# A change to a kernel

A Trainium2 kernel in Tile. Each change is traced through the code before it is run; then its result is given, and at the end why.

## The inputs

From the reference program:

~~~python
D_MODEL = 2048
BATCH = 1
SEQ = 256
DEPTH = 2
D_MIX = D_MODEL
HEAD_DIM = 128
D_ATTN = D_MIX // 2
D_GMLP = D_MIX - D_ATTN
N_HEADS = D_ATTN // HEAD_DIM
GMLP_GROUP = 128
N_GMLP_GROUPS = D_GMLP // GMLP_GROUP
CHUNK = 128
DILATED_PATTERNS = ((128, 1), (512, 4), (2048, 16))
BLK = 64
ROPE_THETA = 10000.0
D_FF = -(-(8 * D_MODEL) // (3 * 256)) * 256
D_IN = 3 * D_ATTN + 2 * D_GMLP
EPS = 1e-6
NEG = -1e30
kernel_name = "hybrid_dilated_attn_gmlp_encoder"
_drawn_inputs = setup_inputs
def setup_inputs(seed: int = 0) -> dict:
    key = jax.random.key(seed)
    ks = jax.random.split(key, 14)
    f32 = jnp.float32
    nrm = lambda k, shape, scale: jax.random.normal(k, shape, f32) * scale
    gain = lambda k, shape: 1.0 + 0.02 * jax.random.normal(k, shape, f32)
    return {
        "x": jax.random.normal(ks[0], (BATCH, SEQ, D_MODEL), f32),
        "norm1_g": gain(ks[1], (DEPTH, D_MODEL)),
        "w_in": nrm(ks[2], (DEPTH, D_MODEL, D_IN), D_MODEL ** -0.5),
        "gmlp_ln_g": gain(ks[3], (DEPTH, D_GMLP)),
        "w_spatial": nrm(ks[4], (DEPTH, N_GMLP_GROUPS, CHUNK, CHUNK), CHUNK ** -0.5),
        "b_spatial": gain(ks[5], (DEPTH, N_GMLP_GROUPS, CHUNK)),
        "mix_norm_attn_g": gain(ks[6], (DEPTH, D_ATTN)),
        "mix_norm_gmlp_g": gain(ks[7], (DEPTH, D_GMLP)),
        "w_out": nrm(ks[8], (DEPTH, D_MIX, D_MODEL), D_MIX ** -0.5),
        "norm2_g": gain(ks[9], (DEPTH, D_MODEL)),
        "w_gate": nrm(ks[10], (DEPTH, D_MODEL, D_FF), D_MODEL ** -0.5),
        "w_up": nrm(ks[11], (DEPTH, D_MODEL, D_FF), D_MODEL ** -0.5),
        "w_down": nrm(ks[12], (DEPTH, D_FF, D_MODEL), D_FF ** -0.5),
        "final_g": gain(ks[13], (D_MODEL,)),
    }
def setup_inputs(seed=0):
    import zlib
    import numpy as np
    out = dict(_drawn_inputs(seed))
    spreads = {}
    factors = {'gmlp_ln_g': 5.87,
     'b_spatial': 5.575,
     'mix_norm_attn_g': 3.695,
     'mix_norm_gmlp_g': 3.834,
     'norm2_g': 3.74,
     'final_g': 2.786}
    for name, (base, spread) in spreads.items():
        noise = np.random.default_rng([zlib.crc32(name.encode()), seed]).standard_normal(out[name].shape)
        drawn = base * np.exp(spread * noise) if base else spread * noise
        out[name] = __import__('jax').numpy.asarray(drawn.astype(out[name].dtype))
    for name, factor in factors.items():
        out[name] = (out[name] * factor).astype(out[name].dtype)
    return out
~~~

## The kernel

This version passes the check below.

~~~python
from contextlib import ExitStack
import concourse.bass as bass
import concourse.tile as tile
from concourse import mybir
from concourse._compat import with_exitstack
from concourse.masks import make_identity
F32 = mybir.dt.float32
F32R = mybir.dt.float32r
AF = mybir.ActivationFunctionType
ALU = mybir.AluOpType
AX = mybir.AxisListType
P = 128
D = 2048
SEQ = 256
DEPTH = 2
NT = SEQ // P
HD = 128
NH = 8
DA = NH * HD
DG = D - DA
NG = DG // P
DFF = 5632
DIN = 3 * DA + 2 * DG
NB = 512
KD = D // P
EPS = 1e-6
NEG = -1e30
SCALE = HD ** -0.5
KR = 4
GC = 2 * KD + 2 * 8
FF_PARTS = (6, 5)
CH = 1024
KCH = {"tok": 2, "feat": 4}
LA_DMA = 2
LA_SPLIT = 3
START = 2
WARM = 4
TAIL = 3
TERMS = ((0, 0), (0, 1), (1, 0))
W_IN = (("q", 0, 0), ("k", 2, 0), ("v", 4, 0), ("q", 1, 1), ("k", 3, 1), ("v", 5, 1),
        ("gv", 8, 0), ("gv", 9, 1), ("u", 6, 0), ("u", 7, 1))
def _units():
    for l in range(DEPTH):
        for what, blk, half in W_IN:
            yield l, "w_in", "tok", 0, KD, blk * NB, what, half
        for what, row, kt in (("oa", 0, NH), ("og", DA, NG)):
            for m in range(KD // 2):
                yield l, "w_out", "feat", row, kt, m * 2 * P, what, m
        j0 = 0
        for i, nj in enumerate(FF_PARTS):
            for m in range(2 * j0, 2 * (j0 + nj)):
                yield l, "w_gate", "feat", 0, KD, m * 2 * P, "gate", m
                yield l, "w_up", "feat", 0, KD, m * 2 * P, "up", m
            form, width = ("feat", 2 * P) if l + 1 < DEPTH else ("tok", NB)
            for m in range(D // width):
                yield l, "w_down", form, j0 * NB, nj * KR, m * width, f"down{i}", m
            j0 += nj
@with_exitstack
def encoder_kernel(ctx: ExitStack, tc: tile.TileContext, x, w, ws, lng, cols, fg, cs, msk, out):
    nc = tc.nc
    PSUM = bass.MemoryType.PSUM
    cpool = ctx.enter_context(tc.tile_pool(name="const", bufs=1))
    xpool = ctx.enter_context(tc.tile_pool(name="x", bufs=5))
    hpool = ctx.enter_context(tc.tile_pool(name="h", bufs=4))
    mpool = ctx.enter_context(tc.tile_pool(name="mf", bufs=6))
    rawp = ctx.enter_context(tc.tile_pool(name="raw", bufs=3))
    hip = ctx.enter_context(tc.tile_pool(name="hi", bufs=4))
    lop = ctx.enter_context(tc.tile_pool(name="lo", bufs=4))
    s4p = ctx.enter_context(tc.tile_pool(name="s4", bufs=4))
    s2p = ctx.enter_context(tc.tile_pool(name="s2", bufs=2))
    smp = ctx.enter_context(tc.tile_pool(name="small", bufs=4))
    mmp = ctx.enter_context(tc.tile_pool(name="mm", bufs=2, space=PSUM))
    sdp = ctx.enter_context(tc.tile_pool(name="sd", bufs=4, space=PSUM))
    ctx.enter_context(tc.manual_schedule())
    ident = cpool.tile([P, P], F32, name="ident")
    make_identity(nc, ident)
    ones = cpool.tile([P, P], F32, name="ones")
    nc.vector.memset(ones, 1.0)
    mhalf = cpool.tile([P, 1], F32, name="mhalf")
    nc.vector.memset(mhalf, -0.5)
    early = cpool.tile([P, 1], F32, name="early")
    nc.scalar.activation(out=early, in_=ones[:, :1], func=AF.Copy)
    warm = sdp.tile([P, P], F32, tag="sd", name="warm")
    for _ in range(WARM):
        nc.tensor.matmul(warm, lhsT=ident, rhs=ident, start=True, stop=True)
    xt = [xpool.tile([P, KR, SEQ], F32, tag="x", name=f"xt_{b}") for b in range(KD // KR)]
    colt = cpool.tile([P, DEPTH * (GC + NG)], F32, name="colt")
    cst = cpool.tile([P, NT, 2, HD], F32, name="cst")
    mskt = cpool.tile([P, NT, SEQ], F32, name="mskt")
    csr = cpool.tile([P, NT, 2, HD], F32, name="csr")
    def load_x(k0, k1):
        b = k0 // KR
        nc.sync.dma_start(out=xt[b][:, k0 - b * KR:k1 - b * KR, :], in_=x[:, k0:k1, :])
    def xpair(m):
        return xt[m // 2][:, 2 * (m % 2):2 * (m % 2) + 2, :]
    def gcol(l, which, k):
        return colt[:, l * GC + {"n1": 0, "a": KD, "g": KD + 8, "n2": KD + 16}[which] + k:][:, 0:1]
    def bcol(l, g):
        c = DEPTH * GC + l * NG + g
        return colt[:, c:c + 1]
    tasks = []
    state = {"slot": 0, "seq": 0}
    def spawn(gen, delay=0, cost=1):
        state["seq"] += 1
        tasks.append([state["slot"] + delay, state["seq"], gen, cost])
    def step(task):
        try:
            n = next(task[2])
            task[0] = state["slot"] + (n or 0)
        except StopIteration:
            tasks.remove(task)
    def run_side(limit=2):
        done = 0
        for task in sorted(tasks, key=lambda z: z[1]):
            if done >= limit:
                break
            if task[0] <= state["slot"]:
                step(task)
                done += task[3]
    def force(cond):
        while not cond():
            assert tasks, "nothing left to run"
            step(min(tasks, key=lambda z: (z[0], z[1])))
    class KTiles:
        def __init__(self, pool, tag, name):
            self.t = pool.tile([P, KR, 2, SEQ], F32R, tag=tag, name=name)
            self.ready = [False] * KR
        def part(self, hl, k, t):
            return self.t[:, k, hl, t * P:(t + 1) * P]
    def put_split(kt, k, src, g):
        hi = kt.t[:, k, 0, :]
        nc.scalar.activation(out=hi, in_=src, func=AF.Copy, scale=g)
        nc.vector.scalar_tensor_tensor(
            out=kt.t[:, k, 1, :], in0=src, scalar=g, in1=hi.bitcast(F32), op0=ALU.mult, op1=ALU.subtract
        )
        kt.ready[k] = True
    def put_split2(kt, k, src):
        hi = kt.t[:, k:k + 2, 0, :]
        nc.scalar.activation(out=hi, in_=src, func=AF.Copy)
        nc.vector.tensor_tensor(out=kt.t[:, k:k + 2, 1, :], in0=src, in1=hi.bitcast(F32), op=ALU.subtract)
        kt.ready[k] = kt.ready[k + 1] = True
    def split_evac(dst, src):
        hi, lo = (dst[:, i].rearrange("p a b -> p (a b)") for i in range(2))
        nc.scalar.activation(out=hi, in_=src, func=AF.Copy)
        nc.vector.tensor_tensor(out=lo, in0=src, in1=hi.bitcast(F32), op=ALU.subtract)
    def transposes(src, k, name):
        ps = sdp.tile([P, 2, NT, P], F32, tag="sd", name=name)
        for j in range(2):
            for t in range(NT):
                nc.tensor.transpose(ps[:, j, t, :], src[:, t, (k + j) * P:(k + j + 1) * P], ident)
        return ps
    def rstd_of(ss, n, name):
        r = smp.tile([P, NT], F32, tag="rstd", name=f"rstd_{name}", bufs=4)
        nc.vector.tensor_scalar(out=r, in0=ss, scalar1=1.0 / n, scalar2=EPS, op0=ALU.mult, op1=ALU.add)
        nc.gpsimd.tensor_tensor(out=r, in0=r, in1=mhalf.to_broadcast([P, NT]), op=ALU.pow)
        return r
    def rstd_over_features(sq, n, name):
        ps = sdp.tile([P, NT], F32, tag="sd", name=f"ss_{name}")
        for t in range(NT):
            nc.tensor.matmul(
                ps[:, t:t + 1], lhsT=sq[:, t * P:(t + 1) * P], rhs=ones[:, :1], start=True, stop=True
            )
        return rstd_of(ps, n, name)
    def to_row(r, name):
        diag = s2p.tile([P, NT, P], F32, tag="sm", name=f"diag_{name}")
        for t in range(NT):
            nc.vector.tensor_scalar(out=diag[:, t, :], in0=ident, scalar1=r[:, t:t + 1], scalar2=None, op0=ALU.mult)
        yield 1
        ps = sdp.tile([P, SEQ], F32, tag="sd", name=f"row_{name}")
        nc.tensor.matmul(ps, lhsT=ones, rhs=diag.rearrange("p t q -> p (t q)"), start=True, stop=True)
        row = smp.tile([P, SEQ], F32, tag="rb", name=f"rb_{name}", bufs=1)
        nc.scalar.activation(out=row, in_=ps, func=AF.Copy)
        return row
    class Norm:
        def __init__(self, l, which):
            self.l, self.which = l, which
            self.acc = s2p.tile([P, 2, SEQ], F32, tag="acc", name=f"acc_{which}_{l}", bufs=1)
            self.blocks = [None] * (KD // KR)
            self.n = 0
            self.rstd = None
        def put(self, m):
            l, w = self.l, self.which
            b, k = divmod(2 * m, KR)
            if self.blocks[b] is None:
                self.blocks[b] = KTiles(hpool, "h", f"h_{w}_{l}_{b}")
            for j in range(2):
                put_split(self.blocks[b], k + j, xt[b][:, k + j, :], gcol(l, w, 2 * m + j))
        def square(self, m):
            assert m == self.n
            if m == 0:
                nc.scalar.activation(out=self.acc, in_=xpair(m), func=AF.Square)
            else:
                sq = s2p.tile([P, 2, SEQ], F32, tag="junk", name=f"sq_{self.which}_{self.l}_{m}", bufs=1)
                nc.scalar.activation(out=sq, in_=xpair(m), func=AF.Square)
                nc.gpsimd.tensor_tensor(out=self.acc, in0=self.acc, in1=sq, op=ALU.add)
            self.n += 1
        def finish(self):
            name = f"{self.which}_{self.l}"
            a0 = self.acc[:, 0, :]
            nc.vector.tensor_tensor(out=a0, in0=a0, in1=self.acc[:, 1, :], op=ALU.add)
            yield 1
            r = rstd_over_features(a0, D, name)
            if self.which == "n2":
                yield 1
                r = yield from to_row(r, name)
            self.rstd = r
        def pair(self, m):
            self.square(m)
            yield 1
            self.put(m)
            if self.n == KD // 2:
                yield from self.finish()
        def early(self, m, wait):
            self.put(m)
            yield wait
            self.square(m)
            if self.n == KD // 2:
                yield 1
                yield from self.finish()
        def scale(self, t):
            force(lambda: self.rstd is not None)
            return self.rstd[:, t:t + 1]
        def row(self):
            force(lambda: self.rstd is not None)
            return self.rstd
        def lhs(self, k):
            force(lambda: self.blocks[k // KR] is not None and self.blocks[k // KR].ready[k % KR])
            return self.blocks[k // KR], k % KR
    class Mixer:
        def __init__(self, l, norm):
            self.l, self.norm = l, norm
            self.qk = {}
            self.done_heads = 0
            self.a = [None, None]
            self.g = [None, None]
            self.s2 = s2p.tile([P, SEQ], F32, tag="s2a", name=f"s2a_{l}", bufs=1)
            self.o = None
            self.ssg = smp.tile([P, NT, 2], F32, tag="ssg", name=f"ssg_{l}")
            self.v = [None, None]
            self.u = [None, None]
            self.gv = None
            self.csr = False
            self.gv_ready = False
        def load(self):
            l = self.l
            self.lng = s4p.tile([P, DG], F32, tag="s4", name=f"lng_{l}")
            self.ws = s4p.tile([P, NG, P], F32, tag="s4", name=f"ws_{l}")
            nc.sync.dma_start(out=self.ws, in_=ws[l])
            nc.sync.dma_start(out=self.lng, in_=lng[l:l + 1, :].to_broadcast([P, DG]))
            yield 0
        def rope(self, name, half, ps):
            if not self.csr:
                while self.norm.rstd is None:
                    yield 1
                for t in range(NT):
                    nc.vector.tensor_scalar(
                        out=csr[:, t], in0=cst[:, t], scalar1=self.norm.scale(t), scalar2=None, op0=ALU.mult
                    )
                self.csr = True
            dst = s4p.tile([P, NT, NB], F32, tag="s4", name=f"{name}n_{self.l}_{half}")
            for t in range(NT):
                src = ps[:, t].rearrange("p (h d) -> p h d", d=HD)
                a = dst[:, t, :].rearrange("p (h d) -> p h d", d=HD)
                b = s2p.tile([P, 4, HD], F32, tag="junk", name=f"rb_{name}_{self.l}_{half}_{t}", bufs=1)
                cos = csr[:, t:t + 1, 0, :].to_broadcast([P, 4, HD])
                h2 = HD // 2
                sn = csr[:, t:t + 1, 1, :]
                nc.vector.tensor_tensor(out=a, in0=src, in1=cos, op=ALU.mult)
                nc.vector.tensor_tensor(
                    out=b[:, :, :h2], in0=src[:, :, h2:], in1=sn[:, :, :h2].to_broadcast([P, 4, h2]), op=ALU.mult
                )
                nc.vector.tensor_tensor(
                    out=b[:, :, h2:], in0=src[:, :, :h2], in1=sn[:, :, h2:].to_broadcast([P, 4, h2]), op=ALU.mult
                )
                nc.vector.tensor_tensor(
                    out=dst[:, t, :], in0=dst[:, t, :], in1=b.rearrange("p h d -> p (h d)"), op=ALU.add
                )
                yield 1
            self.qk[name, half] = dst
            if name == "k":
                for h in range(4):
                    spawn(self.head(half * 4 + h), delay=2, cost=2)
        def value(self, half, ps):
            v = mpool.tile([P, 2, NT, NB], F32R, tag="mf", name=f"v_{self.l}_{half}")
            if half == 0:
                self.o = mpool.tile([P, NH, SEQ], F32, tag="mf", name=f"o_{self.l}")
            for t in range(NT):
                nc.scalar.activation(out=v[:, 0, t, :], in_=ps[:, t], func=AF.Copy, scale=self.norm.scale(t))
                nc.vector.scalar_tensor_tensor(
                    out=v[:, 1, t, :], in0=ps[:, t], scalar=self.norm.scale(t), in1=v[:, 0, t, :].bitcast(F32),
                    op0=ALU.mult, op1=ALU.subtract,
                )
            self.v[half] = v
        def head(self, h):
            l = self.l
            half, hh = divmod(h, 4)
            q, k = self.qk["q", half], self.qk["k", half]
            ps = sdp.tile([P, 2, NT, P], F32, tag="sd", name=f"qkp_{l}_{h}")
            for i, src in enumerate((q, k)):
                for t in range(NT):
                    nc.tensor.transpose(ps[:, i, t, :], src[:, t, hh * HD:(hh + 1) * HD], ident)
            qkT = s2p.tile([P, 2, 2, SEQ], F32R, tag="qkT", name=f"qkT_{l}_{h}")
            split_evac(qkT, ps.rearrange("p a t q -> p (a t q)"))
            yield 2
            sp = sdp.tile([P, NT, SEQ], F32, tag="sd", name=f"sp_{l}_{h}")
            for t in range(NT):
                for n, (a, b) in enumerate(TERMS):
                    nc.tensor.matmul(
                        sp[:, t, :], lhsT=qkT[:, a, 0, t * P:(t + 1) * P], rhs=qkT[:, b, 1, :],
                        start=(n == 0), stop=(n == len(TERMS) - 1),
                    )
            sm = s2p.tile([P, NT, SEQ], F32, tag="sm", name=f"sm_{l}_{h}")
            nc.vector.scalar_tensor_tensor(
                out=sm.rearrange("p t k -> p (t k)"), in0=sp.rearrange("p t k -> p (t k)"), scalar=SCALE,
                in1=mskt.rearrange("p t k -> p (t k)"), op0=ALU.mult, op1=ALU.add,
            )
            mx = smp.tile([P, NT], F32, tag="mx", name=f"mx_{l}_{h}")
            nc.vector.tensor_reduce(out=mx, in_=sm, axis=AX.X, op=ALU.max, negate=True)
            den = smp.tile([P, NT], F32, tag="den", name=f"den_{l}_{h}")
            for t in range(NT):
                nc.scalar.activation(
                    out=sm[:, t, :], in_=sm[:, t, :], func=AF.Exp, bias=mx[:, t:t + 1], accum_out=den[:, t:t + 1]
                )
            rden = smp.tile([P, NT], F32, tag="rden", name=f"rden_{l}_{h}")
            nc.vector.reciprocal(out=rden, in_=den)
            for t in range(NT):
                nc.vector.tensor_scalar(
                    out=sm[:, t, :], in0=sm[:, t, :], scalar1=rden[:, t:t + 1], scalar2=None, op0=ALU.mult
                )
            yield 3
            pt = sdp.tile([P, NT, NT, P], F32, tag="sd", name=f"ptp_{l}_{h}")
            for c in range(NT):
                for t in range(NT):
                    nc.tensor.transpose(pt[:, c, t, :], sm[:, t, c * P:(c + 1) * P], ident)
            pT = s2p.tile([P, 2, NT, SEQ], F32R, tag="pT", name=f"pT_{l}_{h}")
            split_evac(pT, pt.rearrange("p c t q -> p (c t q)"))
            yield 2
            while self.v[half] is None:
                yield 1
            v = self.v[half]
            op = sdp.tile([P, SEQ], F32, tag="sd", name=f"op_{l}_{h}")
            for c in range(NT):
                for n, (a, b) in enumerate(TERMS):
                    nc.tensor.matmul(
                        op, lhsT=v[:, a, c, hh * HD:(hh + 1) * HD], rhs=pT[:, b, c, :],
                        start=(c == 0 and n == 0), stop=(c == NT - 1 and n == len(TERMS) - 1),
                    )
            nc.scalar.activation(out=self.o[:, h, :], in_=op, func=AF.Copy, scale=gcol(l, "a", h))
            if self.done_heads == 0:
                nc.scalar.activation(out=self.s2, in_=op, func=AF.Square)
            else:
                sq = s2p.tile([P, SEQ], F32, tag="junk", name=f"sqa_{l}_{h}", bufs=1)
                nc.scalar.activation(out=sq, in_=op, func=AF.Square)
                nc.vector.tensor_tensor(out=self.s2, in0=self.s2, in1=sq, op=ALU.add)
            self.done_heads += 1
            if self.done_heads == NH:
                yield 2
                r = rstd_over_features(self.s2, DA, f"a_{l}")
                yield 1
                r = yield from to_row(r, f"a_{l}")
                for b in range(2):
                    self.a[b] = KTiles(mpool, "mf", f"a_{l}_{b}")
                    for k in range(0, KR, 2):
                        yield 1
                        src = self.o[:, b * KR + k:b * KR + k + 2, :]
                        nc.vector.tensor_tensor(
                            out=src, in0=src, in1=r.rearrange("p (a t) -> p a t", a=1).to_broadcast([P, 2, SEQ]), op=ALU.mult
                        )
                        put_split2(self.a[b], k, src)
        def gate_v(self, half, ps):
            if self.gv is None:
                self.gv = mpool.tile([P, NT, DG], F32, tag="mf", name=f"gv_{self.l}")
                self.bn = smp.tile([P, NT, 2, 6], F32, tag="bn", name=f"bn_{self.l}", bufs=1)
            for t in range(NT):
                dst = self.gv[:, t, half * NB:(half + 1) * NB]
                nc.scalar.activation(out=dst, in_=ps[:, t], func=AF.Gelu, scale=self.norm.scale(t))
                nc.vector.bn_stats(out=self.bn[:, t, half, :], in_=dst)
            if half == 1:
                spawn(self.layernorm())
        def layernorm(self):
            l = self.l
            mv = smp.tile([P, NT, 2], F32, tag="mv", name=f"mv_{l}", bufs=1)
            for t in range(NT):
                nc.vector.bn_aggr(out=mv[:, t, :], in_=self.bn[:, t])
            ve = smp.tile([P, NT], F32, tag="ve", name=f"ve_{l}", bufs=1)
            nc.vector.tensor_scalar(out=ve, in0=mv[:, :, 1], scalar1=EPS, scalar2=None, op0=ALU.add)
            r = smp.tile([P, NT], F32, tag="lnr", name=f"lnr_{l}", bufs=1)
            nc.gpsimd.tensor_tensor(out=r, in0=ve, in1=mhalf.to_broadcast([P, NT]), op=ALU.pow)
            yield 1
            for t in range(NT):
                nc.vector.tensor_scalar(
                    out=self.gv[:, t, :], in0=self.gv[:, t, :], scalar1=mv[:, t, 0:1], scalar2=r[:, t:t + 1],
                    op0=ALU.subtract, op1=ALU.mult,
                )
                nc.vector.tensor_tensor(out=self.gv[:, t, :], in0=self.gv[:, t, :], in1=self.lng, op=ALU.mult)
                yield 1
            yield 1
            self.gv_ready = True
        def gate_u(self, half, ps):
            u = s4p.tile([P, NT, NB], F32, tag="s4", name=f"u_{self.l}_{half}")
            for t in range(NT):
                nc.scalar.activation(out=u[:, t, :], in_=ps[:, t], func=AF.Gelu, scale=self.norm.scale(t))
            spawn(self.gating(half, u))
        def gating(self, half, u):
            l = self.l
            while not self.gv_ready:
                yield 1
            for g0 in (0, 2):
                mp = sdp.tile([P, 2, NT, P], F32, tag="sd", name=f"mix_{l}_{half}_{g0}")
                for j in range(2):
                    g = half * 4 + g0 + j
                    nc.tensor.matmul(
                        mp[:, j], lhsT=self.ws[:, g, :], rhs=self.gv[:, :, g * P:(g + 1) * P], start=True, stop=True
                    )
                for j in range(2):
                    g = half * 4 + g0 + j
                    uu = u[:, :, (g0 + j) * P:(g0 + j + 1) * P]
                    nc.vector.scalar_tensor_tensor(
                        out=uu, in0=mp[:, j], scalar=bcol(l, g), in1=uu, op0=ALU.add, op1=ALU.mult
                    )
                yield 1
            for t in range(NT):
                junk = s2p.tile([P, NB], F32, tag="junk", name=f"junkg_{l}_{half}_{t}", bufs=1)
                nc.scalar.activation(out=junk, in_=u[:, t, :], func=AF.Square, accum_out=self.ssg[:, t, half:half + 1])
            self.u[half] = u
            if half == 0:
                return
            tot = smp.tile([P, NT], F32, tag="totg", name=f"totg_{l}")
            nc.vector.tensor_tensor(out=tot, in0=self.ssg[:, :, 0], in1=self.ssg[:, :, 1], op=ALU.add)
            r = rstd_of(tot, DG, f"g_{l}")
            yield 1
            for b, u in enumerate(self.u):
                for t in range(NT):
                    nc.scalar.activation(out=u[:, t, :], in_=u[:, t, :], func=AF.Copy, scale=r[:, t:t + 1])
                yield 2
                kt = KTiles(mpool, "mf", f"g_{l}_{b}")
                self.g[b] = kt
                for k in (0, 2):
                    ps = transposes(u, k, f"tpg_{l}_{b}_{k}")
                    yield 1
                    for j in range(2):
                        put_split(kt, k + j, ps[:, j].rearrange("p t q -> p (t q)"), gcol(l, "g", b * KR + k + j))
        def lhs_a(self, k):
            force(lambda: self.a[k // KR] is not None and self.a[k // KR].ready[k % KR])
            return self.a[k // KR], k % KR
        def lhs_g(self, k):
            force(lambda: self.g[k // KR] is not None and self.g[k // KR].ready[k % KR])
            return self.g[k // KR], k % KR
    def add_halves(m, ps):
        xb = xpair(m)
        for i in range(2):
            nc.vector.tensor_tensor(out=xb, in0=ps[:, :, i * SEQ:(i + 1) * SEQ], in1=xb, op=ALU.add)
    class Ffn:
        def __init__(self, l, norm):
            self.l, self.norm = l, norm
            self.blocks = {}
            self.nat = None
        def scaled(self, what, m, ps):
            t = s4p.tile([P, 2, 2, SEQ], F32, tag="s4", name=f"{what}_{self.l}_{m}")
            rb = self.norm.row().rearrange("p (a t) -> p a t", a=1).to_broadcast([P, 4, SEQ])
            nc.vector.tensor_tensor(
                out=t.rearrange("p f a t -> p (f a) t"), in0=ps.rearrange("p f (a t) -> p (f a) t", a=2), in1=rb,
                op=ALU.mult,
            )
            return t
        def gate(self, m, ps):
            t = self.scaled("gt", m, ps)
            sil = s2p.tile([P, 2, SEQ], F32, tag="sm", name=f"sil_{self.l}_{m}")
            nc.vector.tensor_tensor(out=sil, in0=t[:, :, 0, :], in1=t[:, :, 1, :], op=ALU.add)
            nc.scalar.activation(out=sil, in_=sil, func=AF.Silu)
            self.sil = sil
        def up(self, m, ps):
            t = self.scaled("up", m, ps)
            ff = t[:, :, 0, :]
            nc.vector.tensor_tensor(out=ff, in0=ff, in1=t[:, :, 1, :], op=ALU.add)
            nc.vector.tensor_tensor(out=ff, in0=ff, in1=self.sil, op=ALU.mult)
            j, k = divmod(2 * m, KR)
            if j not in self.blocks:
                self.blocks[j] = KTiles(mpool, "mf", f"ff_{self.l}_{j}")
            put_split2(self.blocks[j], k, ff)
        def lhs(self, k):
            j = k // KR
            force(lambda: j in self.blocks and self.blocks[j].ready[k % KR])
            return self.blocks[j], k % KR
        def turn(self):
            self.nat = []
            for b in range(D // NB):
                nat = xpool.tile([P, NT, NB], F32, tag="x", name=f"xn_{b}")
                for t in range(NT):
                    ps = sdp.tile([P, KR, P], F32, tag="sd", name=f"tpx_{b}_{t}")
                    for k in range(KR):
                        nc.tensor.transpose(ps[:, k, :], xt[b][:, k, t * P:(t + 1) * P], ident)
                    yield 1
                    nc.scalar.activation(out=nat[:, t, :], in_=ps.rearrange("p k d -> p (k d)"), func=AF.Copy)
                self.nat.append(nat)
                yield 1
        def down(self, n, ps, ts=range(NT)):
            force(lambda: self.nat is not None and len(self.nat) > n)
            for t in ts:
                xb = self.nat[n][:, t, :]
                nc.vector.tensor_tensor(out=xb, in0=ps[:, t], in1=xb, op=ALU.add)
    class Final:
        def __init__(self, nat):
            self.nat = nat
            self.ss = smp.tile([P, NT, D // NB], F32, tag="ssx", name="ss_f", bufs=1)
            self.fg = hpool.tile([P, D], F32, tag="h", name="fg")
            nc.sync.dma_start(out=self.fg, in_=fg.to_broadcast([P, D]))
            self.pre = smp.tile([P, NT], F32, tag="pre", name="pre_f", bufs=1)
        def square(self, b, t):
            junk = s2p.tile([P, NB], F32, tag="junk", name=f"junk_f_{b}_{t}", bufs=1)
            nc.scalar.activation(
                out=junk, in_=self.nat[b][:, t, :], func=AF.Square, accum_out=self.ss[:, t, b:b + 1]
            )
        def block(self, b):
            for t in range(NT):
                self.square(b, t)
            for t in range(NT):
                xb = self.nat[b][:, t, :]
                nc.vector.tensor_tensor(out=xb, in0=xb, in1=self.fg[:, b * NB:(b + 1) * NB], op=ALU.mult)
            if b == D // NB - 2:
                tot = smp.tile([P, NT], F32, tag="tot", name="tot_f", bufs=1)
                nc.vector.tensor_reduce(out=tot, in_=self.ss[:, :, :b + 1], axis=AX.X, op=ALU.add)
                nc.vector.tensor_scalar(
                    out=self.pre, in0=tot, scalar1=1.0 / D, scalar2=EPS, op0=ALU.mult, op1=ALU.add
                )
            yield 0
        def last(self, t):
            n = D // NB - 1
            self.square(n, t)
            ms = smp.tile([P, 1], F32, tag="msf", name=f"ms_f_{t}", bufs=2)
            nc.vector.tensor_scalar(
                out=ms, in0=self.ss[:, t, n:n + 1], scalar1=1.0 / D, scalar2=self.pre[:, t:t + 1],
                op0=ALU.mult, op1=ALU.add,
            )
            r = smp.tile([P, 1], F32, tag="rf", name=f"r_f_{t}", bufs=2)
            nc.gpsimd.tensor_tensor(out=r, in0=ms, in1=mhalf, op=ALU.pow)
            for b in range(n + 1):
                sl = slice(b * NB, (b + 1) * NB)
                xb = self.nat[b][:, t, :]
                if b == n:
                    nc.vector.scalar_tensor_tensor(
                        out=xb, in0=xb, scalar=r, in1=self.fg[:, sl], op0=ALU.mult, op1=ALU.mult
                    )
                elif b == 1:
                    nc.scalar.activation(out=xb, in_=xb, func=AF.Copy, scale=r)
                else:
                    nc.vector.tensor_scalar(out=xb, in0=xb, scalar1=r, scalar2=None, op0=ALU.mult)
                nc.sync.dma_start(out=out[t * P:(t + 1) * P, sl], in_=xb)
    norms, mixers, ffns = {}, {}, {}
    final = None
    last_part = f"down{len(FF_PARTS) - 1}"
    def before(l, what, idx):
        nonlocal final
        if (what, idx) == ("q", 0):
            mixers[l] = Mixer(l, norms["n1", l])
        elif (what, idx) == ("gv", 0):
            spawn(mixers[l].load())
        elif (what, idx) == ("og", 0):
            norms["n2", l] = Norm(l, "n2")
        elif (what, idx) == ("gate", 0):
            ffns[l] = Ffn(l, norms["n2", l])
            if l + 1 == DEPTH:
                spawn(ffns[l].turn(), delay=8)
        elif (what, idx) == (last_part, 0):
            if l + 1 < DEPTH:
                norms["n1", l + 1] = Norm(l + 1, "n1")
            else:
                final = Final(ffns[l].nat)
    def lhs(l, what, idx, k):
        if what == "oa":
            return mixers[l].lhs_a(k)
        if what == "og":
            return mixers[l].lhs_g(k)
        if what in ("gate", "up"):
            return norms["n2", l].lhs(k)
        if what.startswith("down"):
            return ffns[l].lhs(sum(FF_PARTS[:int(what[4:])]) * KR + k)
        return norms["n1", l].lhs(k)
    def done(l, what, idx, ps, ts=range(NT)):
        if what in ("q", "k"):
            spawn(mixers[l].rope(what, idx, ps))
        elif what == "v":
            mixers[l].value(idx, ps)
        elif what == "gv":
            mixers[l].gate_v(idx, ps)
        elif what == "u":
            mixers[l].gate_u(idx, ps)
        elif what in ("oa", "og"):
            add_halves(idx, ps)
            if what == "og":
                spawn(norms["n2", l].pair(idx), delay=1)
        elif what == "gate":
            ffns[l].gate(idx, ps)
        elif what == "up":
            ffns[l].up(idx, ps)
        elif l + 1 < DEPTH:
            add_halves(idx, ps)
            if what == last_part:
                spawn(norms["n1", l + 1].pair(idx), delay=1)
        else:
            ffns[l].down(idx, ps, ts)
            if what == last_part:
                if idx < D // NB - 1:
                    spawn(final.block(idx), delay=2)
                else:
                    for t in ts:
                        final.last(t)
    units = list(_units())
    chunks = [(u, k) for u, un in enumerate(units) for k in range(0, un[4], KCH[un[2]])]
    raw_t, hl_t = {}, {}
    pos = {"dma": 0, "split": 0}
    def dma_to(i):
        while pos["dma"] <= min(i, len(chunks) // 2 - 1):
            r = pos["dma"]
            t = rawp.tile([P, 2, CH], F32, tag="raw", name=f"raw_{r}")
            if r < START:
                for c in range(2):
                    nc.sync.dma_start(out=t[:, c], in_=w[r, :, c])
                    if r == 0 and c == 0:
                        load_x(2, KR)
            else:
                nc.sync.dma_start(out=t, in_=w[r])
            raw_t[r] = t
            pos["dma"] += 1
    def split_to(i):
        while pos["split"] <= min(i, len(chunks) - 1):
            c = pos["split"]
            src = raw_t[c // 2][:, c % 2]
            hi = hip.tile([P, CH], F32R, tag="hi", name=f"hi_{c}")
            lo = lop.tile([P, CH], F32R, tag="lo", name=f"lo_{c}")
            pieces = 2 if c == 0 else 1
            for p in range(pieces):
                sl = slice(p * CH // pieces, (p + 1) * CH // pieces)
                nc.scalar.activation(out=hi[:, sl], in_=src[:, sl], func=AF.Copy)
                nc.vector.tensor_tensor(out=lo[:, sl], in0=src[:, sl], in1=hi[:, sl].bitcast(F32), op=ALU.subtract)
            kc = KCH[units[chunks[c][0]][2]]
            hl_t[c] = tuple(z.rearrange("p (k n) -> p k n", k=kc) for z in (hi, lo))
            if c % 2:
                del raw_t[c // 2]
            pos["split"] += 1
    norms["n1", 0] = Norm(0, "n1")
    load_x(0, 2)
    nc.sync.dma_start(out=colt, in_=cols)
    for b in range(KD // KR):
        dma_to(b)
        if b + 1 < KD // KR:
            load_x((b + 1) * KR, (b + 2) * KR)
    nc.sync.dma_start(out=cst, in_=cs)
    nc.sync.dma_start(out=mskt, in_=msk)
    first = [norms["n1", 0].early(m, 5) for m in range(KD // 2)]
    next(first[0])
    split_to(0)
    next(first[1])
    for m, gen in enumerate(first):
        spawn(gen, delay=m + 3 if m < 2 else m - 2)
    ps, ready = None, []
    for i, (u, k0) in enumerate(chunks):
        state["slot"] = i
        l, _, form, _, kt, _, what, idx = units[u]
        dma_to(i // 2 + LA_DMA)
        split_to(i + min(LA_SPLIT, 1 + i // 2))
        if k0 == 0:
            before(l, what, idx)
            ps = mmp.tile([P, 2, NB], F32, tag="mm", name=f"mm_{u}")
        acts = [lhs(l, what, idx, k0 + j) for j in range(KCH[form])]
        ready.append((k0, acts, hl_t.pop(i)))
        if i + 1 < len(chunks) and i >= len(chunks) - TAIL:
            continue
        for t in range(2):
            for k1, acts, wt in ready:
                for j, (a, ka) in enumerate(acts):
                    k = k1 + j
                    if form == "tok":
                        for n, (hl, wl) in enumerate(TERMS):
                            nc.tensor.matmul(
                                ps[:, t], lhsT=a.part(hl, ka, t), rhs=wt[wl][:, j, :],
                                start=(k == 0 and n == 0), stop=(k == kt - 1 and n == len(TERMS) - 1),
                            )
                        continue
                    lo_first = k == kt - 1
                    for wl in (1, 0) if lo_first else (0, 1):
                        nc.tensor.matmul(
                            ps[:, t, :SEQ if wl else 2 * SEQ], lhsT=wt[wl][:, j, t * P:(t + 1) * P],
                            rhs=a.t[:, ka, 0, :] if wl else a.t[:, ka].rearrange("p a t -> p (a t)"),
                            start=(k == 0 and wl == 0), stop=(lo_first and wl == 0),
                        )
            if i + 1 == len(chunks):
                done(l, what, idx, ps, (t,))
        ready.clear()
        if k0 + KCH[form] == kt and i + 1 < len(chunks):
            done(l, what, idx, ps)
        run_side()
    force(lambda: not tasks)
_NAMES = ["x", "w", "ws", "lng", "cols", "fg", "cs", "msk"]
def _stream(np, weights):
    parts = []
    for l, name, form, row, kt, col, _, _ in _units():
        kc = KCH[form]
        n = CH // kc
        a = weights[name][l, row:row + kt * P, col:col + n].reshape(kt // kc, kc, P, n)
        parts.append(a.transpose(0, 2, 1, 3).reshape(kt // kc, P, CH))
    a = np.concatenate(parts)
    return a.reshape(len(a) // 2, 2, P, CH).transpose(0, 2, 1, 3)
def _constants(np):
    pos = np.arange(SEQ, dtype=np.float32)
    inv = np.float32(10000.0) ** (-np.arange(0, HD, 2, dtype=np.float32) / np.float32(HD))
    ang = (pos[:, None] * inv[None, :].astype(np.float32)).astype(np.float32)
    cos, sin = np.cos(ang), np.sin(ang)
    cs = np.stack([np.concatenate([cos, cos], 1), np.concatenate([-sin, sin], 1)], 1).astype(np.float32)
    cs = cs.reshape(NT, P, 2, HD).transpose(1, 0, 2, 3)
    i = np.arange(SEQ)
    d = i[None, :] - i[:, None]
    count = np.zeros((SEQ, SEQ), np.int64)
    for window, dil in ((128, 1), (512, 4), (2048, 16)):
        side = window // (2 * dil)
        count += (d % dil == 0) & (np.abs(d) // dil <= side)
    m = np.where(count > 0, np.log(np.maximum(count, 1)), NEG).astype(np.float32)
    m = m.reshape(NT, P, SEQ).transpose(1, 0, 2)
    return np.ascontiguousarray(cs), np.ascontiguousarray(m)
def kernel(x, norm1_g, w_in, gmlp_ln_g, w_spatial, b_spatial, mix_norm_attn_g, mix_norm_gmlp_g, w_out,
           norm2_g, w_gate, w_up, w_down, final_g):
    import numpy as np
    import concourse.bacc as bacc
    from concourse.bass_utils import run_bass_kernel_spmd
    f = lambda a: np.asarray(a)
    x, w_spatial, final_g = f(x), f(w_spatial), f(final_g)
    per = [np.concatenate([f(g)[l].reshape(-1, P).T for g in (norm1_g, mix_norm_attn_g, mix_norm_gmlp_g, norm2_g)], 1)
           for l in range(DEPTH)]
    per += [f(b_spatial)[l].T for l in range(DEPTH)]
    cs, msk = _constants(np)
    data = {
        "x": x.reshape(SEQ, KD, P).transpose(2, 1, 0),
        "w": _stream(np, {"w_in": f(w_in), "w_out": f(w_out), "w_gate": f(w_gate), "w_up": f(w_up), "w_down": f(w_down)}),
        "ws": w_spatial.transpose(0, 3, 1, 2),
        "lng": f(gmlp_ln_g),
        "cols": np.concatenate(per, 1),
        "fg": final_g.reshape(1, D),
        "cs": cs,
        "msk": msk,
    }
    nc = bacc.Bacc("TRN2", target_bir_lowering=False, num_devices=1)
    arrays, args = {}, []
    for name in _NAMES:
        a = np.ascontiguousarray(data[name])
        arrays[f"in_{name}"] = a
        args.append(nc.dram_tensor(f"in_{name}", a.shape, mybir.dt.from_np(a.dtype), kind="ExternalInput").ap())
    args.append(nc.dram_tensor("out_0", (SEQ, D), F32, kind="ExternalOutput").ap())
    with tile.TileContext(nc) as tc:
        encoder_kernel(tc, *args)
    r = run_bass_kernel_spmd(nc, [arrays], core_ids=[0])
    return r.results[0]["out_0"].reshape(1, SEQ, D)
~~~

## The check

Each version is built for the chip and then run in the instruction-level simulator with its race detector on. The run must end, and the outputs must be finite and agree with the reference within bounds. A version can fail by a data race, a semaphore race, a deadlock, NaN or inf, wrong values, a read of memory that it has not written, or a refusal by the build. The simulator fills memory that was never written with NaN and refuses most reads of bytes that still belong to an earlier tile. Tile gives a tile its slot at its first write; tiles of one tag take their slots in the order in which the code first writes them, while other ready work may be reordered; a deadlock over slots is found when the kernel is built.

## Change 1, to the kernel above

~~~diff
--- before.py
+++ after.py
@@ -37,12 +37,16 @@
 WARM = 4
 TAIL = 3
 TERMS = ((0, 0), (0, 1), (1, 0))
-W_IN = (("q", 0, 0), ("k", 2, 0), ("v", 4, 0), ("q", 1, 1), ("k", 3, 1), ("v", 5, 1),
-        ("gv", 8, 0), ("gv", 9, 1), ("u", 6, 0), ("u", 7, 1))
+W_IN = tuple(
+    [("v", "tok", 2 * DA + i * NB, i) for i in range(2)]
+    + [(what, "feat", c + m * 2 * P, m) for m in range(NH // 2) for what, c in (("q", 0), ("k", DA))]
+    + [("gv", "tok", 3 * DA + DG + i * NB, i) for i in range(2)]
+    + [("u", "tok", 3 * DA + i * NB, i) for i in range(2)]
+)
 def _units():
     for l in range(DEPTH):
-        for what, blk, half in W_IN:
-            yield l, "w_in", "tok", 0, KD, blk * NB, what, half
+        for what, form, col, idx in W_IN:
+            yield l, "w_in", form, 0, KD, col, what, idx
         for what, row, kt in (("oa", 0, NH), ("og", DA, NG)):
             for m in range(KD // 2):
                 yield l, "w_out", "feat", row, kt, m * 2 * P, what, m
@@ -85,9 +89,9 @@
         nc.tensor.matmul(warm, lhsT=ident, rhs=ident, start=True, stop=True)
     xt = [xpool.tile([P, KR, SEQ], F32, tag="x", name=f"xt_{b}") for b in range(KD // KR)]
     colt = cpool.tile([P, DEPTH * (GC + NG)], F32, name="colt")
-    cst = cpool.tile([P, NT, 2, HD], F32, name="cst")
+    cst = cpool.tile([P, 2, SEQ], F32, name="cst")
     mskt = cpool.tile([P, NT, SEQ], F32, name="mskt")
-    csr = cpool.tile([P, NT, 2, HD], F32, name="csr")
+    csr = cpool.tile([P, 2, SEQ], F32, name="csr")
     def load_x(k0, k1):
         b = k0 // KR
         nc.sync.dma_start(out=xt[b][:, k0 - b * KR:k1 - b * KR, :], in_=x[:, k0:k1, :])
@@ -177,7 +181,7 @@
             self.acc = s2p.tile([P, 2, SEQ], F32, tag="acc", name=f"acc_{which}_{l}", bufs=1)
             self.blocks = [None] * (KD // KR)
             self.n = 0
-            self.rstd = None
+            self.rstd = self.rb = None
         def put(self, m):
             l, w = self.l, self.which
             b, k = divmod(2 * m, KR)
@@ -199,11 +203,9 @@
             a0 = self.acc[:, 0, :]
             nc.vector.tensor_tensor(out=a0, in0=a0, in1=self.acc[:, 1, :], op=ALU.add)
             yield 1
-            r = rstd_over_features(a0, D, name)
-            if self.which == "n2":
-                yield 1
-                r = yield from to_row(r, name)
-            self.rstd = r
+            self.rstd = rstd_over_features(a0, D, name)
+            yield 1
+            self.rb = yield from to_row(self.rstd, name)
         def pair(self, m):
             self.square(m)
             yield 1
@@ -221,8 +223,8 @@
             force(lambda: self.rstd is not None)
             return self.rstd[:, t:t + 1]
         def row(self):
-            force(lambda: self.rstd is not None)
-            return self.rstd
+            force(lambda: self.rb is not None)
+            return self.rb
         def lhs(self, k):
             force(lambda: self.blocks[k // KR] is not None and self.blocks[k // KR].ready[k % KR])
             return self.blocks[k // KR], k % KR
@@ -248,39 +250,37 @@
             nc.sync.dma_start(out=self.ws, in_=ws[l])
             nc.sync.dma_start(out=self.lng, in_=lng[l:l + 1, :].to_broadcast([P, DG]))
             yield 0
-        def rope(self, name, half, ps):
+        def rope(self, name, m, ps):
+            s = s2p.tile([P, 2, SEQ], F32, tag="rp", name=f"s_{name}_{self.l}_{m}", bufs=3)
+            nc.scalar.activation(out=s, in_=ps[:, :, SEQ:], func=AF.Copy)
+            nc.vector.tensor_tensor(out=s, in0=ps[:, :, :SEQ], in1=s, op=ALU.add)
+            spawn(self.turn(name, m, s))
+        def turn(self, name, m, s):
+            while self.norm.rb is None:
+                yield 1
             if not self.csr:
-                while self.norm.rstd is None:
-                    yield 1
-                for t in range(NT):
-                    nc.vector.tensor_scalar(
-                        out=csr[:, t], in0=cst[:, t], scalar1=self.norm.scale(t), scalar2=None, op0=ALU.mult
-                    )
+                nc.vector.tensor_tensor(
+                    out=csr, in0=cst, in1=self.norm.rb.rearrange("p (a t) -> p a t", a=1).to_broadcast([P, 2, SEQ]), op=ALU.mult
+                )
                 self.csr = True
-            dst = s4p.tile([P, NT, NB], F32, tag="s4", name=f"{name}n_{self.l}_{half}")
-            for t in range(NT):
-                src = ps[:, t].rearrange("p (h d) -> p h d", d=HD)
-                a = dst[:, t, :].rearrange("p (h d) -> p h d", d=HD)
-                b = s2p.tile([P, 4, HD], F32, tag="junk", name=f"rb_{name}_{self.l}_{half}_{t}", bufs=1)
-                cos = csr[:, t:t + 1, 0, :].to_broadcast([P, 4, HD])
-                h2 = HD // 2
-                sn = csr[:, t:t + 1, 1, :]
-                nc.vector.tensor_tensor(out=a, in0=src, in1=cos, op=ALU.mult)
-                nc.vector.tensor_tensor(
-                    out=b[:, :, :h2], in0=src[:, :, h2:], in1=sn[:, :, :h2].to_broadcast([P, 4, h2]), op=ALU.mult
-                )
-                nc.vector.tensor_tensor(
-                    out=b[:, :, h2:], in0=src[:, :, :h2], in1=sn[:, :, h2:].to_broadcast([P, 4, h2]), op=ALU.mult
-                )
-                nc.vector.tensor_tensor(
-                    out=dst[:, t, :], in0=dst[:, t, :], in1=b.rearrange("p h d -> p (h d)"), op=ALU.add
-                )
-                yield 1
-            self.qk[name, half] = dst
+            a = s2p.tile([P, 2, SEQ], F32, tag="rp", name=f"ra_{name}_{self.l}_{m}", bufs=3)
+            b = s2p.tile([P, 2, SEQ], F32, tag="rp", name=f"rb_{name}_{self.l}_{m}", bufs=3)
+            cos, sin = csr[:, 0:1, :], csr[:, 1:2, :]
+            nc.gpsimd.tensor_tensor(out=a, in0=s, in1=cos.to_broadcast([P, 2, SEQ]), op=ALU.mult)
+            h = HD // 2
+            for to, of in ((slice(0, h), slice(h, HD)), (slice(h, HD), slice(0, h))):
+                nc.vector.tensor_tensor(out=b[to], in0=s[of], in1=sin[of].to_broadcast([h, 2, SEQ]), op=ALU.mult)
+            yield 1
+            nc.vector.tensor_tensor(out=a, in0=a, in1=b, op=ALU.add)
+            dst = s4p.tile([P, 2, 2, SEQ], F32R, tag="s4", name=f"{name}T_{self.l}_{m}")
+            split_evac(dst, a.rearrange("p f t -> p (f t)"))
+            self.qk[name, m] = dst
             if name == "k":
-                for h in range(4):
-                    spawn(self.head(half * 4 + h), delay=2, cost=2)
+                for f in range(2):
+                    spawn(self.head(2 * m + f), delay=2, cost=2)
         def value(self, half, ps):
+            while self.norm.rstd is None:
+                yield 1
             v = mpool.tile([P, 2, NT, NB], F32R, tag="mf", name=f"v_{self.l}_{half}")
             if half == 0:
                 self.o = mpool.tile([P, NH, SEQ], F32, tag="mf", name=f"o_{self.l}")
@@ -290,23 +290,18 @@
                     out=v[:, 1, t, :], in0=ps[:, t], scalar=self.norm.scale(t), in1=v[:, 0, t, :].bitcast(F32),
                     op0=ALU.mult, op1=ALU.subtract,
                 )
+                yield 1
             self.v[half] = v
         def head(self, h):
             l = self.l
+            m, f = divmod(h, 2)
             half, hh = divmod(h, 4)
-            q, k = self.qk["q", half], self.qk["k", half]
-            ps = sdp.tile([P, 2, NT, P], F32, tag="sd", name=f"qkp_{l}_{h}")
-            for i, src in enumerate((q, k)):
-                for t in range(NT):
-                    nc.tensor.transpose(ps[:, i, t, :], src[:, t, hh * HD:(hh + 1) * HD], ident)
-            qkT = s2p.tile([P, 2, 2, SEQ], F32R, tag="qkT", name=f"qkT_{l}_{h}")
-            split_evac(qkT, ps.rearrange("p a t q -> p (a t q)"))
-            yield 2
+            q, k = self.qk["q", m], self.qk["k", m]
             sp = sdp.tile([P, NT, SEQ], F32, tag="sd", name=f"sp_{l}_{h}")
             for t in range(NT):
                 for n, (a, b) in enumerate(TERMS):
                     nc.tensor.matmul(
-                        sp[:, t, :], lhsT=qkT[:, a, 0, t * P:(t + 1) * P], rhs=qkT[:, b, 1, :],
+                        sp[:, t, :], lhsT=q[:, a, f, t * P:(t + 1) * P], rhs=k[:, b, f, :],
                         start=(n == 0), stop=(n == len(TERMS) - 1),
                     )
             sm = s2p.tile([P, NT, SEQ], F32, tag="sm", name=f"sm_{l}_{h}")
@@ -551,9 +546,9 @@
     last_part = f"down{len(FF_PARTS) - 1}"
     def before(l, what, idx):
         nonlocal final
-        if (what, idx) == ("q", 0):
+        if (what, idx) == ("v", 0):
             mixers[l] = Mixer(l, norms["n1", l])
-        elif (what, idx) == ("gv", 0):
+        elif (what, idx) == ("gv", 1):
             spawn(mixers[l].load())
         elif (what, idx) == ("og", 0):
             norms["n2", l] = Norm(l, "n2")
@@ -578,9 +573,9 @@
         return norms["n1", l].lhs(k)
     def done(l, what, idx, ps, ts=range(NT)):
         if what in ("q", "k"):
-            spawn(mixers[l].rope(what, idx, ps))
+            mixers[l].rope(what, idx, ps)
         elif what == "v":
-            mixers[l].value(idx, ps)
+            spawn(mixers[l].value(idx, ps))
         elif what == "gv":
             mixers[l].gate_v(idx, ps)
         elif what == "u":
@@ -662,6 +657,7 @@
         if k0 == 0:
             before(l, what, idx)
             ps = mmp.tile([P, 2, NB], F32, tag="mm", name=f"mm_{u}")
+            bank = [ps, mmp.tile([P, 2, NB], F32, tag="mm", name="mm_end") if u + 1 == len(units) else ps]
         acts = [lhs(l, what, idx, k0 + j) for j in range(KCH[form])]
         ready.append((k0, acts, hl_t.pop(i)))
         if i + 1 < len(chunks) and i >= len(chunks) - TAIL:
@@ -673,7 +669,7 @@
                     if form == "tok":
                         for n, (hl, wl) in enumerate(TERMS):
                             nc.tensor.matmul(
-                                ps[:, t], lhsT=a.part(hl, ka, t), rhs=wt[wl][:, j, :],
+                                bank[t][:, t], lhsT=a.part(hl, ka, t), rhs=wt[wl][:, j, :],
                                 start=(k == 0 and n == 0), stop=(k == kt - 1 and n == len(TERMS) - 1),
                             )
                         continue
@@ -685,7 +681,7 @@
                             start=(k == 0 and wl == 0), stop=(lo_first and wl == 0),
                         )
             if i + 1 == len(chunks):
-                done(l, what, idx, ps, (t,))
+                done(l, what, idx, bank[t], (t,))
         ready.clear()
         if k0 + KCH[form] == kt and i + 1 < len(chunks):
             done(l, what, idx, ps)
@@ -706,8 +702,7 @@
     inv = np.float32(10000.0) ** (-np.arange(0, HD, 2, dtype=np.float32) / np.float32(HD))
     ang = (pos[:, None] * inv[None, :].astype(np.float32)).astype(np.float32)
     cos, sin = np.cos(ang), np.sin(ang)
-    cs = np.stack([np.concatenate([cos, cos], 1), np.concatenate([-sin, sin], 1)], 1).astype(np.float32)
-    cs = cs.reshape(NT, P, 2, HD).transpose(1, 0, 2, 3)
+    cs = np.stack([np.concatenate([cos, cos], 1).T, np.concatenate([sin, -sin], 1).T], 1).astype(np.float32)
     i = np.arange(SEQ)
     d = i[None, :] - i[:, None]
     count = np.zeros((SEQ, SEQ), np.int64)
~~~

### Trace

1. The diff, in order.
 - `W_IN` and `_units` change from ten "tok" units to v, v, then q/k pairs m = 0..3 in "feat" form (256 columns each), then gv, gv, u, u.
 - `cst` and `csr` become `[P, 2, SEQ]`.
 - `Norm` gains `rb`, and `finish` now makes a row for n1 too (tags "sm", "rb").
 - `rope` becomes an evacuation into an "rp" tile (bufs=3) plus the spawned `turn`. `turn` takes two more "rp" tiles and one "s4" tile.
 - `value` becomes a generator.
 - `head` loses its q and k transposes and tag "qkT", and reads q and k directly.
 - `before` moves the mixer creation and the load.
 - `bank` adds an extra "mm" tile for the last unit.
 - `_constants` transposes cs and swaps the signs of sin.

2. Shapes and stream. A "feat" unit has KCH 4, so KD = 16 gives 4 chunks of `[4, 256]`. The q columns are m*256 and the k columns 1024 + m*256, two heads each. v starts at 2048, u at 3072, gv at 4096; the old blocks 4, 6, 8 times 512 agree. `_stream` derives from the same generator. These close.

3. Rotation values. In `turn`, b[0:64] = s[64:128]*sin[64:128]. Rows 64..127 hold -sin, so the first half gets -x2*sin. b[64:128] = s[0:64]*sin[0:64] gives +x1*sin. The old `[-sin, sin]` was indexed by output, so the swap is consistent. Both inputs of each multiply start at the same partition (64 or 0), so the two-SBUF-input quadrant hazard named in the Trainium skill's VectorE page does not arise. `a` on GpSimd reads SBUF only, never PSUM. `split_evac` writes 2*SEQ columns for hi and for lo, matching dst `[P, 2, 2, SEQ]`, and `head` reads `[:, a, f, ...]`, which is [hi/lo, head]. Closed.

4. Does `value` hold the "mm" banks too long? "mm" has 2 slots. v0 covers chunks 0-7, v1 8-15, q0 16-19. The early norm tasks run thus: squares of pairs 0..7 at slots 3..10, the a0 add at 11, `self.rstd` at 12, diag at 13, row at 14. v0's task is spawned at slot 7 with a later sequence number. It polls, evacuates t=0 at slot 12 and t=1 at 13, and ends at 14. q0's first matmul is written at slot 16, after those reads. v1's task runs at 15, 16, 17, and k0 needs its slot only at 20. Closed for layer 0.

5. Space: "rp" adds 3 × 2 KiB and "qkT" removes 2 × 4 KiB per partition. The sum falls.

6. "s4" has 4 slots. The tiles are qT and kT per m, and heads read them only in their first step, before `yield 3`. kT_1 is the fourth tile. qT_2 comes after the first steps of heads 0 and 1. The suspicion closes.

7. "rp" has 3 slots. `s` is first written inside `done`, while `a` and `b` are first written in the first step of `turn`. The question is what happens if two `s` tiles are pending when a `turn` starts. `a` takes the third slot. `b` then needs a fourth, while `s[of]` of the same turn is still read by the very instructions that write `b`. So every `turn` must start before the next `rope` call. `run_side` decides this: it sorts by sequence number, starts no further step once cost 2 is reached, and each head step costs 2.

8. Slots by hand, with m = 0 and 1.
 - q0 done at 19: turn q0 runs at 19 and 20.
 - k0 done at 23: turn k0 at 23 and 24, spawning heads 0 and 1 for 26.
 - 26: head0 step 1 (next 29). 27: q1 done, s_q1 written; head1 step 1 (next 30) ends the slot.
 - 28: turn q1 step 1. 29: head0 step 2 (next 31). 30: head1 step 2 (next 32).
 - 31: k1 done, s_k1 written; head0 step 3, finished. s_q1 was already read, so the live tiles are a_q1, b_q1 and s_k1: three, which fits.
 - 32: head1 step 3, finished. 33: turn q1 step 2 frees a and b, then turn k1 step 1 takes them. 34: turn k1 step 2, spawning heads 2 and 3 for 36.

9. The next pair.
 - 35: q2 done; turn q2 step 1. 36: head2 step 1 (next 39). 37: head3 step 1 (next 40). 38: turn q2 step 2, finished; a_q2 and b_q2 are released.
 - 39: k2 done, s_k2 written, turn k2 spawned. head2 (older sequence) takes step 2 (next 41), cost 2, break.
 - 40: head3 step 2 (next 42). 41: head2 step 3. 42: head3 step 3. turn k2 has had no step.
 - 43: q3's last chunk. `done` precedes `run_side`, so s_q3 is written first. Only then does turn k2 take its first step.

10. Can something step turn k2 between 39 and 43? `force` steps tasks only when its condition is false. The `lhs` of q3 asks for norm blocks, ready since slot 5, so no. `value` for half 0 is set, so the heads do not poll. The norm and value tasks ended by slot 17.

11. Slots at 43: s_k2 holds one, s_q3 one, and a_k2 takes the third. b_k2 is next in the tag's first-write order. A slot frees only after s_k2's last read (the multiply writing b_k2), after a_k2's last access (the add that reads b_k2), or after s_q3's last read. The reads of s_q3 lie in turn q3, whose outputs are a_q3 and b_q3, both of tag "rp" and first written after b_k2. Each holder waits for b_k2 itself or for a tile behind it. Reordering other ready work cannot help. The cycle is closed in layer 0.

12. Remaining places. `load` at gv 1 needs two "s4" slots, after the q/k tiles. `mm_end` takes the second "mm" slot, free once the previous unit is added into `nat`. Its t=1 matmuls and the reads of `bank[1]` name the same tile. No earlier fault shows there.

13. Weighing: operands, shapes, values and space hold. The slot cycle on "rp" follows from the code's fixed order, so it holds on every schedule. It should be reported when the build allocates slots, as a deadlock at b_k_0_2 (the tile named `rb_k_0_2`).

Verdict before the run: it deadlocks (chance of passing: 4 in 100).

### Result

The version deadlocked.

~~~text
DeadlockException: Deadlock detected!
Tile raw_26_1455 (needed by I-1456, InstDMACopy from kernel.py::617) is waiting for a slot of tag 'raw' of pool 'raw' (bufs=3); all of that tag's slots are held by raw_23_1257, raw_24_1323, raw_25_1374.
Tile rb_k_0_2_1314 (needed by I-1316, InstTensorTensor from kernel.py::272) is waiting for a slot of tag 'rp' of pool 's2' (bufs=3); all of that tag's slots are held by ra_k_0_2_1313, s_k_0_2_1184, s_q_0_3_1310.
If the tiles on a line above must be live at the same time, raise bufs= for their tag or give some of them another tag.
  line 743, in kernel: with tile.TileContext(nc) as tc:
~~~

## Trying a fix

Steps 7 to 11 found this fault: `rb_k_0_2` waits on tag 'rp' (bufs=3), held by `ra_k_0_2`, `s_k_0_2` and `s_q_0_3`; the `raw_26` line is likely knock-on. Four slots alone fall short: both turns start at 43, and `yield 1` keeps the first one's a and b.

~~~diff
--- before.py
+++ after.py
@@ -252,5 +252,5 @@
             yield 0
         def rope(self, name, m, ps):
-            s = s2p.tile([P, 2, SEQ], F32, tag="rp", name=f"s_{name}_{self.l}_{m}", bufs=3)
+            s = s2p.tile([P, 2, SEQ], F32, tag="rp", name=f"s_{name}_{self.l}_{m}", bufs=4)
             nc.scalar.activation(out=s, in_=ps[:, :, SEQ:], func=AF.Copy)
             nc.vector.tensor_tensor(out=s, in0=ps[:, :, :SEQ], in1=s, op=ALU.add)
@@ -264,6 +264,6 @@
                 )
                 self.csr = True
-            a = s2p.tile([P, 2, SEQ], F32, tag="rp", name=f"ra_{name}_{self.l}_{m}", bufs=3)
-            b = s2p.tile([P, 2, SEQ], F32, tag="rp", name=f"rb_{name}_{self.l}_{m}", bufs=3)
+            a = s2p.tile([P, 2, SEQ], F32, tag="rp", name=f"ra_{name}_{self.l}_{m}", bufs=4)
+            b = s2p.tile([P, 2, SEQ], F32, tag="rp", name=f"rb_{name}_{self.l}_{m}", bufs=4)
             cos, sin = csr[:, 0:1, :], csr[:, 1:2, :]
             nc.gpsimd.tensor_tensor(out=a, in0=s, in1=cos.to_broadcast([P, 2, SEQ]), op=ALU.mult)
@@ -271,5 +271,4 @@
             for to, of in ((slice(0, h), slice(h, HD)), (slice(h, HD), slice(0, h))):
                 nc.vector.tensor_tensor(out=b[to], in0=s[of], in1=sin[of].to_broadcast([h, 2, SEQ]), op=ALU.mult)
-            yield 1
             nc.vector.tensor_tensor(out=a, in0=a, in1=b, op=ALU.add)
             dst = s4p.tile([P, 2, 2, SEQ], F32R, tag="s4", name=f"{name}T_{self.l}_{m}")
~~~

Each turn now frees a and b in the step that writes them, so four slots carry one turn and one waiting `s`. By recount, turn k2 runs at 41, before q3 ends at 43, and turn k3 at 50. "rp" takes 8 KiB per partition, what "qkT" gave up. Heads 6 and 7 read the last q/k tiles at 52 and 53, before `load` at 59. A later fault hidden by the deadlock, such as wrong values, remains the main risk. Chance of passing: 86 in 100.

The patched version passed the check.

The run confirms that both changes of the patch together end the slot deadlock and that values hold, `mm_end` and the "s4" tiles included; nothing ran on a chip. The patch cures the fault for the check. The removed `yield 1` gives up the break between the GpSimd product and the add. Neither change ran alone, so "Four slots alone fall short" is a recount. It rests on the vector instructions keeping their written order: the add that would free a slot for `rb_q_0_3` is written after that tile's first write but does not depend on it. Writing the cosine product into `s` after b's reads would save one tile.

## Why change 1 failed

Tiles of one tag are first written in code order, a rule of Tile, so a tile cannot take a slot whose release comes only after that tile's own first write or a later one of the tag. Before the change, `rope` read the "mm" tile itself, and wrote and consumed each "junk" tile within a single step, so no tile waited in that tag for a deferred step.

On a chip. The build stops while the instructions are being ordered, so no program exists and nothing reaches a chip.

The trace in hindsight. The verdict was right, and steps 7 to 11 decided it. Step 11 is false in "a_k2's last access (the add that reads b_k2)": after the add, `split_evac` reads `a` twice more; the cycle stands, since those reads follow the add. Step 12's "after the q/k tiles" for the two "s4" tiles was asserted without a count; the forecast counted it, and the patched version passed with it.

To carry over. When a change splits a producer into an immediate write and a deferred task that takes more tiles of the same tag, run the task scheduler by hand with its priorities and costs, and check at each first write that the tag has a free slot, or one that is released without that write or a later one of the tag. Count the tiles that wait for a deferred step and those held across a `yield`.
